# A change to a kernel

A Trainium2 kernel in raw Bass. Each change is traced through the code before it is run; then its result is given, and at the end why.

## The inputs

From the reference program:

~~~python
D_MODEL = 1024
BATCH = 1
SEQ = 256
DEPTH = 2
CHUNK = 64
N_A_LAYERS = max(1, DEPTH // 2)
N_B_LAYERS = DEPTH - N_A_LAYERS
N_HEADS = 16
HEAD_DIM = D_MODEL // N_HEADS
Q_BLOCK = 128
CONV_K = 31
N_EXPERTS = 16
N_GROUPS = 4
EXPERTS_PER_GROUP = N_EXPERTS // N_GROUPS
TOP_K = 2
D_EXPERT = D_MODEL
MOE_BLOCK = 256
ALPHA = (2.0 * DEPTH) ** 0.25
BETA = (8.0 * DEPTH) ** -0.25
LN_EPS = 1e-5
kernel_name = "yoco_conformer_fox_grouped_moe_deepnorm"
_drawn_inputs = setup_inputs
def setup_inputs(seed: int = 0) -> dict:
    key = jax.random.key(seed)
    ks = jax.random.split(key, 32)
    D, H, F, E = D_MODEL, N_HEADS, D_EXPERT, N_EXPERTS
    f32 = jnp.float32
    def nrm(i, shape, scale):
        return jax.random.normal(ks[i], shape, f32) * scale
    w_kvf = jnp.concatenate([
        nrm(20, (D, D), D ** -0.5),
        nrm(21, (D, D), BETA * D ** -0.5),
        nrm(22, (D, H), 0.1 * D ** -0.5)], axis=1)
    return {
        "x": nrm(0, (BATCH, SEQ, D), 1.0),
        "c": nrm(1, (BATCH, D), 1.0),
        "w_ada": nrm(2, (DEPTH, D, 6 * D), 0.1 * D ** -0.5),
        "b_ada": nrm(3, (DEPTH, 6 * D), 0.01),
        "ln_mix_g": 1.0 + nrm(4, (DEPTH, D), 0.02),
        "ln_mix_b": nrm(5, (DEPTH, D), 0.02),
        "ln_ffn_g": 1.0 + nrm(6, (DEPTH, D), 0.02),
        "ln_ffn_b": nrm(7, (DEPTH, D), 0.02),
        "w_pw1": nrm(8, (N_A_LAYERS, D, 2 * D), D ** -0.5),
        "b_pw1": nrm(9, (N_A_LAYERS, 2 * D), 0.01),
        "w_dw": nrm(10, (N_A_LAYERS, CONV_K, 1, D), CONV_K ** -0.5),
        "b_dw": nrm(11, (N_A_LAYERS, D), 0.01),
        "conv_ln_g": 1.0 + nrm(12, (N_A_LAYERS, D), 0.02),
        "conv_ln_b": nrm(13, (N_A_LAYERS, D), 0.02),
        "w_pw2": nrm(14, (N_A_LAYERS, D, D), BETA * D ** -0.5),
        "b_pw2": nrm(15, (N_A_LAYERS, D), 0.01),
        "w_ada_kv": nrm(16, (D, 2 * D), 0.1 * D ** -0.5),
        "b_ada_kv": nrm(17, (2 * D,), 0.01),
        "w_kvf": w_kvf,
        "b_f": 1.0 + 4.0 * jax.random.uniform(ks[23], (H,), f32),
        "w_q": nrm(24, (N_B_LAYERS, D, D), D ** -0.5),
        "w_o": nrm(25, (N_B_LAYERS, D, D), BETA * D ** -0.5),
        "router_w": nrm(26, (D, E), D ** -0.5),
        "router_b": nrm(27, (E,), 0.01),
        "w_gate": nrm(28, (DEPTH, E, D, F), D ** -0.5),
        "w_up": nrm(29, (DEPTH, E, D, F), D ** -0.5),
        "w_down": nrm(30, (DEPTH, E, F, D), BETA * F ** -0.5),
    }
def setup_inputs(seed=0):
    import zlib
    import numpy as np
    out = dict(_drawn_inputs(seed))
    spreads = {}
    factors = {'b_pw1': 3.617, 'conv_ln_g': 3.615, 'b_ada_kv': 4.046}
    for name, (base, spread) in spreads.items():
        noise = np.random.default_rng([zlib.crc32(name.encode()), seed]).standard_normal(out[name].shape)
        drawn = base * np.exp(spread * noise) if base else spread * noise
        out[name] = __import__('jax').numpy.asarray(drawn.astype(out[name].dtype))
    for name, factor in factors.items():
        out[name] = (out[name] * factor).astype(out[name].dtype)
    return out
~~~

## The kernel

This version passes the check below. Parts that the changes do not touch are left out, as marked.

~~~python
import math
from contextlib import ExitStack
import concourse.bass as bass
from concourse import mybir
F32 = mybir.dt.float32
I32 = mybir.dt.int32
ALU = mybir.AluOpType
ACT = mybir.ActivationFunctionType
AX = mybir.AxisListType
P = 128
BANK = 512
SLOTS = 64
# ... lines 13 to 15 left out
def trunk_kernel(nc, x, c, w_ada, b_ada, ln_mix_g, ln_mix_b, ln_ffn_g, ln_ffn_b,
# ... lines 17 to 19 left out
    DEPTH, E, D, F = w_gate.shape
    SEQ = x.shape[1]
    TAPS = w_dw.shape[1]
    HEADS = b_f.shape[0]
    HD = D // HEADS
    GROUPS, PER = 4, 4
    TT = SEQ // P
    KD = D // P
    KH = KD // 2
    HALF = D // 2
    PAD = TAPS - 1
# ... lines 31 to 33 left out
    ROW_BA, ROW_BB, ROW_BDW, ROW_LNG, ROW_LNB, ROW_C = range(TAPS, TAPS + 6)
    NROWS = TAPS + 6
    ADA_G = 4
    L_ADA0_G0 = 0
    L_PW1 = L_ADA0_G0 + ADA_G
# ... lines 39 to 48 stand in the diff
    L_ADA1_G2 = L_ADA1_G1 + ADA_G
    L_WO = L_ADA1_G2 + ADA_G
# ... lines 51 to 69 left out
    with ctx:
        def sb(name, shape, dt=F32):
            return ctx.enter_context(nc.sbuf_tensor(name, shape, dt))
        def sem(name):
            return ctx.enter_context(nc.semaphore(name))
        ring = sb("ring", [P, RING, KH * D])
        xs = sb("xs", [P, TT, D])
        hs = sb("hs", [P, TT, D])
        hT = sb("hT", [P, KD, SEQ])
        work = sb("work", [P, 7168])
        modv = [sb(f"modv{l}", [P, 3, BANK]) for l in range(DEPTH)]
        modkv = sb("modkv", [P, 1, BANK])
        lnrows = sb("lnrows", [P, D])
        colv = sb("colv", [P, KD, NROWS])
        cact = sb("cact", [P, KD])
        crep = sb("crep", [P, KD, 32])
        rw = sb("rw", [P, KD, E])
        rbias = sb("rbias", [P, E])
        wf = sb("wf", [P, KD, HEADS])
        bf = sb("bf", [HEADS, 1])
        ident = sb("ident", [P, P])
        before = sb("before", [P, P])
# ... lines 92 to 99 stand in the diff
        eps = sb("eps", [P, 1])
        stats = sb("stats", [P, TT, 2, 6])
# ... lines 102 to 112 left out
        r_pos = sb("r_pos", [P, TT, E])
# ... lines 114 to 116 left out
        at = [0]
        def part(n, **kw):
# ... lines 119 to 133 stand in the diff
        colrows = part(D)
# ... lines 135 to 140 stand in the diff
        V = part(TT * D, to="p (t d) -> p t d", t=TT)
        fz = part(SEQ)
# ... lines 143 to 145 left out
        hflat = hs[:, :, :].rearrange("p t d -> p (t d)")
# ... lines 147 to 151 left out
        nmax = hflat[:, 1632:1664].rearrange("p (t h) -> p t h", t=TT)
        rsum = hflat[:, 1664:1696].rearrange("p (t h) -> p t h", t=TT)
# ... lines 154 to 163 stand in the diff
        out_done = sem("out_done")
        dchain = sem("dchain")
        cols_turned = sem("cols_turned")
        cols_copied = sem("cols_copied")
        c_acted = sem("c_acted")
        c_spread = sem("c_spread")
        ada_done = sem("ada_done")
        ada_added = sem("ada_added")
# ... lines 172 to 175 left out
        hT_copied = sem("hT_copied")
        u_mm = sem("u_mm")
# ... lines 178 to 183 stand in the diff
        var_done = sem("var_done")
        csd_ready = sem("csd_ready")
# ... lines 186 to 188 left out
        y_read = sem("y_read")
# ... lines 190 to 197 left out
        G_built = sem("G_built")
        X_summed = sem("X_summed")
        X_copied = sem("X_copied")
        X_turned = sem("X_turned")
        XT_copied = sem("XT_copied")
        gate_done = sem("gate_done")
        sil_ready = sem("sil_ready")
        up_done = sem("up_done")
        hh_ready = sem("hh_ready")
        hh_turned = sem("hh_turned")
        hhT_copied = sem("hhT_copied")
        GW_turned = sem("GW_turned")
        GWT_copied = sem("GWT_copied")
        down_done = sem("down_done")
        yb_copied = sem("yb_copied")
# ... lines 213 to 230 left out
        p_ready = sem("p_ready")
        p_turned = sem("p_turned")
# ... lines 233 to 240 stand in the diff
        @block.sync
        def _(sp):
            def load(index, source, turn=0):
                if isinstance(turn, int):
                    if index + 1 > RING:
                        sp.wait_ge(half_free, index + 1 - RING)
                else:
                    sp.wait_ge(half_free, turn + (index + 1 - RING))
                n = source.shape[-2]
                sp.dma_start(ring[:, index % RING, :].rearrange("p (k f) -> p k f", k=n),
                             source).then_inc(landed[index % RING], 16)
# ... lines 252 to 257 left out
            def load_experts(index, l):
                with sp.Fori(0, E // UNROLL) as turn:
                    for i in range(UNROLL):
                        e = turn * UNROLL + (l * E + i)
                        for m, w in enumerate((gate_h, up_h, down_h)):
# ... lines 263 to 276 stand in the diff
            load_wide(L_ADA1_G1, wide_ada[1][1])
            load_wide(L_ADA1_G2, wide_ada[1][2])
# ... lines 279 to 281 left out
        def _(pool):
            pool.memset(ident[:, :], 0.0).then_inc(consts, 1)
            pool.memset(before[:, :], 1.0).then_inc(consts, 1)
            pool.memset(upto[:, :], 1.0).then_inc(consts, 1)
            pool.memset(cmask[:, :], 0.0).then_inc(consts, 1)
            pool.memset(ones[:, :], 1.0).then_inc(consts, 1)
# ... lines 288 to 294 stand in the diff
            pool.wait_ge(consts, 10)
            pool.affine_select(out=ident[:, :], in_=ident[:, :], compare_op=ALU.not_equal, fill=1.0, base=0,
                               pattern=[[1, P]], channel_multiplier=-1).then_inc(consts, 1)
            pool.affine_select(out=before[:, :], in_=before[:, :], compare_op=ALU.is_gt, fill=0.0, base=0,
                               pattern=[[1, P]], channel_multiplier=-1).then_inc(consts, 1)
            pool.affine_select(out=upto[:, :], in_=upto[:, :], compare_op=ALU.is_ge, fill=0.0, base=0,
# ... lines 301 to 341 stand in the diff
                    act.wait_ge(h_turned, 4 * turned[0] + b + 1)
                    act.activation(hT[:, 2 * b:2 * b + 2, :], PS[:, b, :].rearrange("p (k t) -> p k t", k=2),
                                   ACT.Copy).then_inc(hT_copied, 1)
                turned[0] += 1
            norms = [0]
            def layer_norm_root():
                act.wait_ge(y_ready, norms[0] // TT + 1)
                for t in range(TT):
                    act.activation(hs[:, t, :], PS[:, 2 * t:2 * t + 2, :].rearrange("p b n -> p (b n)"),
                                   ACT.Copy).then_inc(y_read, 1)
                for t in range(TT):
                    act.wait_ge(ln_var, norms[0] + 1)
                    act.activation(rstd[:, t:t + 1], mv[:, t, 1:2], ACT.Sqrt, bias=eps[:, 0:1]).then_inc(ln_sd, 1)
                    norms[0] += 1
# ... lines 356 to 388 stand in the diff
            act.activation(crstd, PS[:, 5, 0:SEQ], ACT.Sqrt, bias=eps[:, 0:1]).then_inc(csd_ready, 1)
            act.wait_ge(cnorm_ready, 1)
            for k in range(KD):
                last = act.activation(hT[:, k, :], CV[:, k, :], ACT.Silu, bias=colv[:, k, ROW_LNB:ROW_LNB + 1],
                                      scale=colv[:, k, ROW_LNG:ROW_LNG + 1])
# ... lines 394 to 399 left out
            for b in range(4):
                act.wait_ge(k_done, 1)
                act.activation(KT[:, 2 * b:2 * b + 2, :], PS[:, 4 + b, :].rearrange("p (k t) -> p k t", k=2),
                               ACT.Copy).then_inc(k_copied, 1)
# ... lines 404 to 436 left out
        def _(pe):
            def quarter(index, k, n):
                return ring[:, index % RING, :].rearrange("p (k f) -> p k f", k=n)[:, k, :]
            def arrived(index, turn=None):
                rounds = index // RING
                if turn is None:
                    pe.wait_ge(landed[index % RING], 16 * (rounds + 1))
                else:
                    pe.wait_ge(landed[index % RING], turn * (16 * TURN // RING) + 16 * (rounds + 1))
            owed = [0]
            def behind(ins):
# ... lines 448 to 468 stand in the diff
                if n >= 2:
                    pe.wait_ge(spread_used, n - 1)
# ... lines 471 to 534 left out
            def moe(index, l):
# ... lines 536 to 545 left out
                pe.matmul(PS[:, B_UP, E:2 * E], ones[:, :], r_sel[:, 0, :], start=True, stop=False)
                pe.matmul(PS[:, B_UP, E:2 * E], before[:, :], r_sel[:, 1, :], start=False, stop=True)
# ... lines 548 to 616 stand in the diff
                last.then_inc(y_ready, 1)
# ... lines 618 to 624 stand in the diff
            last.then_inc(cols_turned, 1)
            pe.wait_ge(c_spread, 1)
            ada(L_ADA0_G0, 0)
            pe.wait_ge(ada_added, 1)
# ... lines 629 to 652 stand in the diff
                if k == 0:
                    behind(last)
            last.then_inc(mean_done, 1)
            pe.wait_ge(sq_ready, 1)
            for k in range(KD):
                last = pe.matmul(PS[:, 5, 0:SEQ], ones_d[:, :], hflat[:, k * SEQ:(k + 1) * SEQ],
                                 start=(k == 0), stop=(k == KD - 1))
# ... lines 660 to 665 stand in the diff
                    last = pe.matmul(PS[:, 2 * t + q, :], ones[0:1, :], brow[0:1, q * BANK:(q + 1) * BANK],
# ... lines 667 to 681 stand in the diff
            project_T(L_WK, 4, k_done)
            project(L_WV, 0, v_done)
# ... lines 684 to 711 left out
            def scores(h):
                b, r, hp = 4 + h % 2, HD * (h % 2), h // 2
                one_h = ident[0:HEADS, h:h + 1].to_broadcast([HEADS, P])
                for t in range(TT):
# ... lines 716 to 720 left out
                    last = pe.matmul(PS[:, b, o + n - P:o + n], ident[:, :], cmask[:, :], start=False, stop=True,
                                     skip_group_check=True)
# ... lines 723 to 739 left out
            for i in range(HEADS + 2):
                if i < HEADS:
                    scores(i)
                if 1 <= i <= HEADS:
# ... lines 744 to 751 stand in the diff
            norm_spreads(1, 0)
            spread_mod(modv[1], 4)
# ... lines 754 to 758 left out
        def _(dve):
# ... lines 760 to 771 left out
            def add_ada(tile, g, bank):
                adas[0] += 1
                dve.wait_ge(ada_done, adas[0])
                dve.scalar_tensor_tensor(out=tile[:, g, :], in0=tile[:, g, :], scalar=plus1[:, g:g + 1],
                                         in1=PS[:, bank, :], op0=ALU.add, op1=ALU.add).then_inc(ada_added, 1)
# ... lines 777 to 829 left out
            def moe(l):
# ... lines 831 to 852 left out
                dve.tensor_tensor(selg, selg, gb, ALU.mult).then_inc(sel_ready, 1)
# ... lines 854 to 864 left out
                for m in range(2, SEQ // SLOTS):
                    dst = r_n if m < SEQ // SLOTS - 1 else blocks_i
# ... lines 867 to 897 stand in the diff
            dve.wait_ge(consts, CONSTS)
            dve.wait_ge(cols_turned, 1)
# ... lines 900 to 918 stand in the diff
                    last = dve.scalar_tensor_tensor(out=CV[:, f, :], in0=U[:, f, j:j + SEQ], scalar=colv[:, f, j:j + 1],
                                                    in1=CV[:, f, :], op0=ALU.mult, op1=ALU.add)
# ... lines 921 to 928 stand in the diff
            dve.wait_ge(cen_ready, 1)
            dve.wait_ge(csd_ready, 1)
            link(dve.reciprocal(crstd, crstd))
# ... lines 932 to 942 stand in the diff
                for q in range(2):
                    dve.wait_ge(v_done, 1)
                    dve.tensor_copy(V[:, t, q * BANK:(q + 1) * BANK], PS[:, 2 * t + q, :]).then_inc(v_copied, 1)
# ... lines 946 to 948 left out
            dve.tensor_tensor(fe[0:HEADS, :], fe[0:HEADS, :], fz[0:HEADS, :], ALU.max).then_inc(fz_ready, 1)
# ... lines 950 to 955 left out
            dve.tensor_copy(ltok, PS[:, 0, 0:TT * HEADS].rearrange("p (t h) -> p t h", t=TT)).then_inc(ltok_copied, 1)
# ... lines 957 to 1006 left out
    shape = arrays["in_x_dram"].shape
# ... lines 1008 to 1011 left out
~~~

## The check

Each version is built for the chip and then run in the instruction-level simulator with its race detector on. The run must end, and the outputs must be finite and agree with the reference within bounds. A version can fail by a data race, a semaphore race, a deadlock, NaN or inf, wrong values, a read of memory that it has not written, or a refusal by the build. The simulator fills memory that was never written with NaN and refuses most reads of bytes that still belong to an earlier tile.

## Change 1, to the kernel above

~~~diff
--- before.py
+++ after.py
@@ -39,10 +39,10 @@
     L_ADA0_G1 = L_PW1 + 4
     L_ADA0_G2 = L_ADA0_G1 + ADA_G
     L_PW2 = L_ADA0_G2 + ADA_G
-    L_MOE0 = L_PW2 + 2
-    L_ADAKV = L_MOE0 + 6 * E
+    L_ADAKV = L_PW2 + 2
     L_ADA1_G0 = L_ADAKV + ADA_G
-    L_WK = L_ADA1_G0 + ADA_G
+    L_MOE0 = L_ADA1_G0 + ADA_G
+    L_WK = L_MOE0 + 6 * E
     L_WV = L_WK + 2
     L_WQ = L_WV + 2
     L_ADA1_G1 = L_WQ + 2
@@ -92,8 +92,7 @@
         upto = sb("upto", [P, P])
         ones = sb("ones", [P, P])
         ones_d = sb("ones_d", [P, P])
-        slot1 = sb("slot1", [P, SEQ])
-        slot1i = sb("slot1i", [P, SEQ], I32)
+        slot1 = sb("slot1", [P, SEQ + SLOTS])
         cmask = sb("cmask", [P, P])
         plus1 = sb("plus1", [P, 3])
         later = sb("later", [P, 2 * GROUPS, PER])
@@ -119,15 +118,14 @@
             a = work[:, at[0]:at[0] + n]
             at[0] += n
             return a.rearrange(kw["to"], **{k: v for k, v in kw.items() if k != "to"}) if kw else a
-        Xg = part(BANK)
-        XT = part(BANK, to="p (c s) -> p c s", c=KH)
-        sil = part(BANK)
-        hh = part(BANK)
-        hhT = part(BANK, to="p (c s) -> p c s", c=KH)
-        yb = part(BANK)
-        G = part(TT * SLOTS, to="p (t s) -> p t s", t=TT)
-        GW = part(TT * P, to="p (t q s) -> p t q s", t=TT, q=2)
-        GWT = part(SEQ)
+        Xg = [part(BANK) for _ in range(2)]
+        XT = [part(BANK, to="p (c s) -> p c s", c=KH) for _ in range(2)]
+        hh = [part(BANK) for _ in range(2)]
+        hhT = [part(BANK, to="p (c s) -> p c s", c=KH) for _ in range(2)]
+        yb = [part(BANK) for _ in range(2)]
+        G = [part(TT * SLOTS, to="p (t s) -> p t s", t=TT) for _ in range(2)]
+        GW = [part(TT * P, to="p (t q s) -> p t q s", t=TT, q=2) for _ in range(2)]
+        GWT = [part(SEQ) for _ in range(2)]
         at[0] = 0
         U = part(KD * (SEQ + PAD), to="p (k t) -> p k t", k=KD)
         CV = part(KD * SEQ, to="p (k t) -> p k t", k=KD)
@@ -135,6 +133,7 @@
         brow = part(D)
         SG = part(2 * SEQ, to="p (b t) -> p b t", b=2)
         crstd = part(SEQ)
+        tap = crstd
         at[0] = 0
         KT = part(KD * SEQ, to="p (k t) -> p k t", k=KD)
         QT = part(KD * SEQ, to="p (k t) -> p k t", k=KD)
@@ -154,10 +153,15 @@
         rinv = hflat[:, 1696:1728].rearrange("p (t h) -> p t h", t=TT)
         PS = ctx.enter_context(nc.psum_tensor("PS", [P, 8, BANK], F32))
         B_GATE, B_UP, B_Y, B_M = 4, 5, 6, 7
+        X_BANK, XT_BANK = (7, 5), (6, 4)
+        GATE_BANK, UP_BANK = (4, 6), (5, 7)
+        HT_BANK, GWT_BANK, DOWN_BANK = (4, 6), (5, 7), (5, 7)
         landed = [sem(f"landed{i}") for i in range(RING)]
         half_free = sem("half_free")
         consts = sem("consts")
-        small_in = sem("small_in")
+        colrows_in = sem("colrows_in")
+        mod0_in = sem("mod0_in")
+        later_in = sem("later_in")
         x_in = sem("x_in")
         rows_in = [sem(f"rows_in{l}") for l in range(DEPTH)]
         x_done = sem("x_done")
@@ -178,6 +182,9 @@
         sig_ready = sem("sig_ready")
         u_ready = sem("u_ready")
         conv_ready = sem("conv_ready")
+        diag_ready = sem("diag_ready")
+        diag_used = sem("diag_used")
+        pchain = sem("pchain")
         mean_done = sem("mean_done")
         cen_ready = sem("cen_ready")
         sq_ready = sem("sq_ready")
@@ -233,8 +240,15 @@
         pT_copied = sem("pT_copied")
         o_done = sem("o_done")
         o_copied = sem("o_copied")
+        CONV_DVE, CONV_PE, CONV_POOL = (0, 1, 2, 3, 4), (5, 6), (7,)
+        DVE_STEPS = (("u", 0), ("conv", 0), ("u", 1), ("conv", 1), ("u", 2), ("u", 3), ("conv", 2), ("u", 4),
+                     ("u", 5), ("conv", 3), ("u", 6), ("u", 7), ("conv", 4))
+        DIAGS = 16
+        def diag(n):
+            return hs[:, :, :].rearrange("p t d -> p (t d)")[:, (n % DIAGS) * P:(n % DIAGS + 1) * P]
         CONSTS = 17
-        SMALL = 16 * 23
+        COLROWS = 16 * 6
+        LATER = 16 * 13
         ROWS = 16 * 4
         SPREADS0 = 10
         block = ctx.enter_context(nc.Block())
@@ -263,14 +277,17 @@
                             for h in range(2):
                                 load(index + 6 * i + 2 * m + h,
                                      w[bass.ds(e, 1), h].rearrange("o p k f -> (o p) k f"), turn * TURN)
+            for r, w in ((0, w_dw[0, :, 0, :]), (ROW_BA, b_pw1.rearrange("o (r d) -> (o r) d", r=2)), (ROW_BDW, b_dw),
+                         (ROW_LNG, conv_ln_g), (ROW_LNB, conv_ln_b), (ROW_C, c)):
+                sp.dma_start(colrows[r:r + w.shape[0], :], w).then_inc(colrows_in, 16)
             load_wide(L_ADA0_G0, wide_ada[0][0])
             load_wide(L_PW1, wide_pw1)
             load_wide(L_ADA0_G1, wide_ada[0][1])
             load_wide(L_ADA0_G2, wide_ada[0][2])
             load_pair(L_PW2, pw2_h)
-            load_experts(L_MOE0, 0)
             load_wide(L_ADAKV, wide_kv)
             load_wide(L_ADA1_G0, wide_ada[1][0])
+            load_experts(L_MOE0, 0)
             load_pair(L_WK, wk_h)
             load_pair(L_WV, wv_h)
             load_pair(L_WQ, wq_h)
@@ -288,7 +305,8 @@
             pool.memset(ones_d[:, :], 1.0 / D).then_inc(consts, 1)
             pool.memset(plus1[:, :], 1.0).then_inc(consts, 1)
             pool.memset(eps[:, :], LN_EPS).then_inc(consts, 1)
-            pool.iota(slot1i[:, :], [[1, SEQ]], base=1, channel_multiplier=0).then_inc(consts, 1)
+            slot1i = work[:, 0:SEQ + SLOTS].bitcast(I32)
+            pool.iota(slot1i, [[1, SEQ + SLOTS]], base=1 - SLOTS, channel_multiplier=0).then_inc(consts, 1)
             for v in range(PER):
                 last = pool.memset(later[:, :, v:v + 1], float(PER - 1 - v))
             last.then_inc(consts, 1)
@@ -301,41 +319,52 @@
                                pattern=[[1, P]], channel_multiplier=-1).then_inc(consts, 1)
             pool.affine_select(out=cmask[:, :], in_=cmask[:, :], compare_op=ALU.is_ge, fill=MASKED, base=0,
                                pattern=[[-1, P]], channel_multiplier=1).then_inc(consts, 1)
-            pool.tensor_copy(slot1[:, :], slot1i[:, :]).then_inc(consts, 1)
+            pool.tensor_copy(slot1[:, :], slot1i).then_inc(consts, 1)
             pool.wait_ge(consts, CONSTS - 2)
             pool.memset(plus1[0:64, 0:1], 0.0).then_inc(consts, 1)
             pool.wait_ge(consts, CONSTS - 1)
             pool.memset(plus1[64:P, 1:2], 0.0).then_inc(consts, 1)
+            steps = 0
+            for f in CONV_POOL:
+                pool.wait_ge(u_ready, f + 1)
+                pool.wait_ge(cols_copied, 1)
+                pool.tensor_scalar(CV[:, f, :], U[:, f, 0:SEQ], colv[:, f, 0:1], colv[:, f, ROW_BDW:ROW_BDW + 1],
+                                   ALU.mult, ALU.add).then_inc(pchain, 1)
+                steps += 1
+                for j in range(1, TAPS):
+                    pool.tensor_scalar(tap[:, :], U[:, f, j:j + SEQ], colv[:, f, j:j + 1], None,
+                                       ALU.mult).then_inc(pchain, 1)
+                    pool.wait_ge(pchain, steps + 1)
+                    last = pool.tensor_tensor(CV[:, f, :], CV[:, f, :], tap[:, :], ALU.add)
+                    if j < TAPS - 1:
+                        last.then_inc(pchain, 1)
+                        pool.wait_ge(pchain, steps + 2)
+                    steps += 2
+                last.then_inc(conv_ready, 1)
             pool.wait_ge(spread_used, SPREADS0)
             for r, w in enumerate((ln_mix_g, ln_mix_b, ln_ffn_g, ln_ffn_b)):
                 pool.dma_start(lnrows[32 * r:32 * r + 1, :], w[1:2, :]).then_inc(rows_in[1], 16)
         @block.scalar
         def _(act):
+            def spread_bias(tile, w, n, signal):
+                for q in range(4):
+                    src = w.rearrange("(g q n) -> q g n", g=n, q=4)[q:q + 1]
+                    act.dma_start(tile[32 * q:32 * q + 32, :, :], src.to_broadcast([32, n, BANK])).then_inc(signal, 16)
+            spread_bias(modv[0], b_ada[0], 3, mod0_in)
             for t in range(TT):
                 act.dma_start(xs[:, t, :], x[0, t * P:(t + 1) * P, :]).then_inc(x_in, 16)
-            act.dma_start(colrows[0:TAPS, :], w_dw[0, :, 0, :]).then_inc(small_in, 16)
-            act.dma_start(colrows[ROW_BA:ROW_BB + 1, :], b_pw1.rearrange("o (r d) -> (o r) d", r=2)).then_inc(small_in, 16)
-            act.dma_start(colrows[ROW_BDW:ROW_BDW + 1, :], b_dw).then_inc(small_in, 16)
-            act.dma_start(colrows[ROW_LNG:ROW_LNG + 1, :], conv_ln_g).then_inc(small_in, 16)
-            act.dma_start(colrows[ROW_LNB:ROW_LNB + 1, :], conv_ln_b).then_inc(small_in, 16)
-            act.dma_start(colrows[ROW_C:ROW_C + 1, :], c).then_inc(small_in, 16)
-            for q in range(4):
-                for l in range(DEPTH):
-                    src = b_ada[l].rearrange("(g q n) -> q g n", g=3, q=4)[q:q + 1]
-                    act.dma_start(modv[l][32 * q:32 * q + 32, :, :], src.to_broadcast([32, 3, BANK])).then_inc(small_in, 16)
-                src = b_ada_kv.rearrange("(g q n) -> q g n", g=1, q=4)[q:q + 1]
-                act.dma_start(modkv[32 * q:32 * q + 32, :, :], src.to_broadcast([32, 1, BANK])).then_inc(small_in, 16)
-            act.dma_start(brow[0:1, :], b_pw2).then_inc(small_in, 16)
-            act.dma_start(rw[:, :, :], router_w.rearrange("(k p) e -> p k e", p=P)).then_inc(small_in, 16)
-            act.dma_start(rbias[:, :], router_b.rearrange("(o e) -> o e", o=1).to_broadcast([P, E])).then_inc(small_in, 16)
-            for r, w in enumerate((ln_mix_g, ln_mix_b, ln_ffn_g, ln_ffn_b)):
-                act.dma_start(lnrows[32 * r:32 * r + 1, :], w[0:1, :]).then_inc(rows_in[0], 16)
-            with nc.allow_non_contiguous_dma(reason="small"):
-                act.dma_start(wf[:, :, :], w_kvf[:, 2 * D:2 * D + HEADS].rearrange("(k p) e -> p k e", p=P)).then_inc(small_in, 16)
-                act.dma_start(bf[:, :], b_f.rearrange("(h o) -> h o", o=1)).then_inc(small_in, 16)
             act.wait_ge(consts, CONSTS)
             act.wait_ge(cols_copied, 1)
             act.activation(cact[:, :], colv[:, :, ROW_C], ACT.Silu).then_inc(c_acted, 1)
+            spread_bias(modv[1], b_ada[1], 3, later_in)
+            spread_bias(modkv, b_ada_kv, 1, later_in)
+            act.dma_start(brow[0:1, :], b_pw2).then_inc(later_in, 16)
+            act.dma_start(rw[:, :, :], router_w.rearrange("(k p) e -> p k e", p=P)).then_inc(later_in, 16)
+            act.dma_start(rbias[:, :], router_b.rearrange("(o e) -> o e", o=1).to_broadcast([P, E])).then_inc(later_in, 16)
+            act.dma_start(wf[:, :, :], w_kvf[:, 2 * D:2 * D + HEADS].rearrange("(k p) e -> p k e", p=P)).then_inc(later_in, 16)
+            act.dma_start(bf[:, :], b_f.rearrange("(h o) -> h o", o=1)).then_inc(later_in, 16)
+            for r, w in enumerate((ln_mix_g, ln_mix_b, ln_ffn_g, ln_ffn_b)):
+                act.dma_start(lnrows[32 * r:32 * r + 1, :], w[0:1, :]).then_inc(rows_in[0], 16)
             turned = [0]
             def copy_hT():
                 for b in (0, 2):
@@ -356,33 +385,59 @@
             def moe(l):
                 act.wait_ge(lmax_ready, l + 1)
                 act.activation(r_ex[:, :, :], r_ex[:, :, :], ACT.Exp).then_inc(lexp_ready, 1)
-                def block_of_slots():
-                    q1 = act.snap(n_act) + 1
-                    act.wait_ge(X_summed, q1)
-                    act.activation(Xg, PS[:, B_M, :], ACT.Copy).then_inc(X_copied, 1)
-                    act.wait_ge(gate_done, q1)
-                    act.activation(sil, PS[:, B_GATE, :], ACT.Silu).then_inc(sil_ready, 1)
-                    act.wait_ge(hh_turned, q1)
-                    act.activation(hhT.rearrange("p c s -> p (c s)"), PS[:, B_M, :], ACT.Copy).then_inc(hhT_copied, 1)
-                    act.wait_ge(down_done, q1)
-                    act.activation(yb, PS[:, B_Y, :], ACT.Copy).then_inc(yb_copied, 1)
-                    act.reg_add(n_act, n_act, 1)
+                def take_x(b, n):
+                    act.wait_ge(X_summed, n)
+                    act.activation(Xg[b], PS[:, X_BANK[b], :], ACT.Copy).then_inc(X_copied, 1)
+                def gate(b, n):
+                    act.wait_ge(gate_done, n)
+                    act.activation(hh[b], PS[:, GATE_BANK[b], :], ACT.Silu).then_inc(sil_ready, 1)
+                def take_result(b, n):
+                    act.wait_ge(hh_turned, n)
+                    act.activation(hhT[b].rearrange("p c s -> p (c s)"), PS[:, HT_BANK[b], :],
+                                   ACT.Copy).then_inc(hhT_copied, 1)
+                    act.wait_ge(down_done, n)
+                    act.activation(yb[b], PS[:, DOWN_BANK[b], :], ACT.Copy).then_inc(yb_copied, 1)
                 act.wait_ge(routed, l + 1)
                 with act.Fori(0, E) as e:
                     blocks = act.value_load(blocks_i[0:1, bass.ds(e, 1)], min_val=1, max_val=SEQ // SLOTS)
+                    with act.If(blocks > 2):
+                        with act.Fori(0, blocks - 2):
+                            n = act.snap(n_act) + 1
+                            take_x(0, n)
+                            gate(0, n)
+                            take_result(0, n)
+                            act.reg_add(n_act, n_act, 1)
+                    n = act.snap(n_act) + 1
+                    take_x(0, n)
                     with act.If(blocks > 1):
-                        with act.Fori(0, blocks - 1):
-                            block_of_slots()
-                    block_of_slots()
+                        take_x(1, n + 1)
+                    gate(0, n)
+                    with act.If(blocks > 1):
+                        gate(1, n + 1)
+                    take_result(0, n)
+                    with act.If(blocks > 1):
+                        take_result(1, n + 1)
+                        act.reg_add(n_act, n_act, 1)
+                    act.reg_add(n_act, n_act, 1)
             n_act = ctx.enter_context(act.register("blocks_act"))
             act.reg_mov(n_act, 0)
             copy_hT()
             for f in range(KD):
-                act.wait_ge(u_mm, 1)
+                act.wait_ge(u_mm, f + 1)
                 if f >= 2:
                     act.wait_ge(u_ready, f - 1)
                 act.activation(SG[:, f % 2, :], PS[:, f, SEQ:2 * SEQ], ACT.Sigmoid,
                                bias=colv[:, f, ROW_BB:ROW_BB + 1]).then_inc(sig_ready, 1)
+            for i, f in enumerate(CONV_PE):
+                for j in range(TAPS):
+                    n = i * TAPS + j
+                    if n >= DIAGS:
+                        act.wait_ge(diag_used, n - DIAGS + 1)
+                    act.activation(diag(n), ident[:, :], ACT.Copy, scale=colv[:, f, j:j + 1]).then_inc(diag_ready, 1)
+            for i, f in enumerate(CONV_PE):
+                act.wait_ge(diag_used, (i + 1) * TAPS)
+                act.activation(CV[:, f, :], PS[:, f, 0:SEQ], ACT.Identity,
+                               bias=colv[:, f, ROW_BDW:ROW_BDW + 1]).then_inc(conv_ready, 1)
             act.wait_ge(cen_ready, 1)
             act.activation(hflat, CV.rearrange("p k t -> p (k t)"), ACT.Square).then_inc(sq_ready, 1)
             act.wait_ge(var_done, 1)
@@ -448,21 +503,24 @@
                 if owed[0]:
                     ins.then_inc(half_free, owed[0])
                     owed[0] = 0
+            def ada_load(index, j, bank):
+                arrived(index + j)
+                for kk in range(2):
+                    k = 2 * j + kk
+                    for q in range(4):
+                        last = pe.matmul(PS[32 * q:32 * q + 32, bank, :], crep[:, k, :],
+                                         quarter(index + j, kk, 2)[:, q * BANK:(q + 1) * BANK],
+                                         start=(k == 0), stop=(k == KD - 1), tile_position=(0, 32 * q))
+                        if kk == q == 0:
+                            behind(last)
+                if j < ADA_G - 1:
+                    last.then_inc(half_free, 1)
+                else:
+                    last.then_inc(ada_done, 1)
+                    owed[0] = 1
             def ada(index, bank):
                 for j in range(ADA_G):
-                    arrived(index + j)
-                    for kk in range(2):
-                        k = 2 * j + kk
-                        for q in range(4):
-                            last = pe.matmul(PS[32 * q:32 * q + 32, bank, :], crep[:, k, :],
-                                             quarter(index + j, kk, 2)[:, q * BANK:(q + 1) * BANK],
-                                             start=(k == 0), stop=(k == KD - 1), tile_position=(0, 32 * q))
-                            if k == 0 and q == 0:
-                                behind(last)
-                    if j < ADA_G - 1:
-                        last.then_inc(half_free, 1)
-                last.then_inc(ada_done, 1)
-                owed[0] = 1
+                    ada_load(index, j, bank)
             spreads = [0]
             def spread_row(row, col=None):
                 n = spreads[0]
@@ -548,69 +606,93 @@
                 pe.matmul(PS[0:1, B_M, 0:E], ones[:, 0:1], r_sel[:, 0, :], start=True, stop=False)
                 pe.matmul(PS[0:1, B_M, 0:E], ones[:, 0:1], r_sel[:, 1, :], start=False,
                           stop=True).then_inc(pos_done, 1)
-                def block_of_slots(index, turn, final):
-                    q1 = pe.snap(n_pe) + 1
-                    pe.wait_ge(G_built, q1)
+                def gather(b, n):
+                    pe.wait_ge(G_built, n)
                     for t in range(TT):
                         for q in range(2):
-                            last = pe.matmul(PS[SLOTS * q:SLOTS * (q + 1), B_M, :], G[:, t, :],
+                            last = pe.matmul(PS[SLOTS * q:SLOTS * (q + 1), X_BANK[b], :], G[b][:, t, :],
                                              hs[:, t, q * BANK:(q + 1) * BANK], start=(t == 0),
                                              stop=(t == TT - 1), tile_position=(0, SLOTS * q),
                                              skip_group_check=True)
                     last.then_inc(X_summed, 1)
-                    pe.wait_ge(X_copied, q1)
+                    pe.wait_ge(X_copied, n)
                     for cc in range(KH):
-                        last = pe.transpose(PS[:, B_Y, cc * P:(cc + 1) * P], Xg[:, cc * P:(cc + 1) * P], ident[:, :])
+                        last = pe.transpose(PS[:, XT_BANK[b], cc * P:(cc + 1) * P], Xg[b][:, cc * P:(cc + 1) * P],
+                                            ident[:, :])
                     last.then_inc(X_turned, 1)
-                    pe.wait_ge(XT_copied, q1)
-                    def product(m, bank, stationary, done, free_previous):
-                        for h in range(2):
-                            arrived(index + 2 * m + h, turn)
-                            for kk in range(KH):
-                                for q in range(2):
-                                    last = pe.matmul(PS[SLOTS * q:SLOTS * (q + 1), bank, :],
-                                                     stationary[:, kk, SLOTS * h:SLOTS * (h + 1)],
-                                                     quarter(index + 2 * m + h, kk, KH)[:, q * BANK:(q + 1) * BANK],
-                                                     start=(h == 0 and kk == 0), stop=(h == 1 and kk == KH - 1),
-                                                     tile_position=(0, SLOTS * q), skip_group_check=True)
-                                    if free_previous and h == kk == q == 0:
-                                        last.then_inc(half_free, 1)
-                            if final and h == 0:
-                                last.then_inc(half_free, 1)
-                        last.then_inc(done, 1)
-                    product(0, B_GATE, XT, gate_done, False)
-                    product(1, B_UP, XT, up_done, final)
-                    pe.wait_ge(hh_ready, q1)
+                    pe.wait_ge(XT_copied, n)
+                def product(load, turn, bank, stationary, done, frees):
+                    for h in range(2):
+                        arrived(load + h, turn)
+                        for kk in range(KH):
+                            for q in range(2):
+                                last = pe.matmul(PS[SLOTS * q:SLOTS * (q + 1), bank, :],
+                                                 stationary[:, kk, SLOTS * h:SLOTS * (h + 1)],
+                                                 quarter(load + h, kk, KH)[:, q * BANK:(q + 1) * BANK],
+                                                 start=(h == 0 and kk == 0), stop=(h == 1 and kk == KH - 1),
+                                                 tile_position=(0, SLOTS * q), skip_group_check=True)
+                                if frees and h == kk == q == 0:
+                                    last.then_inc(half_free, frees)
+                    last.then_inc(done, 1)
+                def down(b, n, load, turn, frees):
+                    pe.wait_ge(hh_ready, n)
                     for cc in range(KH):
-                        last = pe.transpose(PS[:, B_M, cc * P:(cc + 1) * P], hh[:, cc * P:(cc + 1) * P], ident[:, :])
-                        if final and cc == 0:
-                            last.then_inc(half_free, 1)
+                        last = pe.transpose(PS[:, HT_BANK[b], cc * P:(cc + 1) * P], hh[b][:, cc * P:(cc + 1) * P],
+                                            ident[:, :])
+                        if frees and cc == 0:
+                            last.then_inc(half_free, frees)
                     last.then_inc(hh_turned, 1)
                     for t in range(TT):
-                        last = pe.transpose(PS[:, B_GATE, t * P:(t + 1) * P],
-                                            GW[:, t, :, :].rearrange("p q s -> p (q s)"), ident[:, :])
+                        last = pe.transpose(PS[:, GWT_BANK[b], t * P:(t + 1) * P],
+                                            GW[b][:, t, :, :].rearrange("p q s -> p (q s)"), ident[:, :])
                     last.then_inc(GW_turned, 1)
-                    pe.wait_ge(hhT_copied, q1)
-                    product(2, B_Y, hhT, down_done, False)
-                    pe.wait_ge(GWT_copied, q1)
-                    pe.wait_ge(yb_copied, q1)
+                    pe.wait_ge(hhT_copied, n)
+                    pe.wait_ge(GWT_copied, n)
+                    product(load, turn, DOWN_BANK[b], hhT[b], down_done, 0)
+                def combine(b, n, frees):
+                    pe.wait_ge(yb_copied, n)
                     for t in range(TT):
                         for q in range(2):
-                            last = pe.matmul(PS[:, 2 * t + q, :], GWT[SLOTS * q:SLOTS * (q + 1), t * P:(t + 1) * P],
-                                             yb[SLOTS * q:SLOTS * (q + 1), :], start=False, stop=False,
+                            last = pe.matmul(PS[:, 2 * t + q, :],
+                                             GWT[b][SLOTS * q:SLOTS * (q + 1), t * P:(t + 1) * P],
+                                             yb[b][SLOTS * q:SLOTS * (q + 1), :], start=False, stop=False,
                                              skip_group_check=True)
-                            if final and t == q == 0:
-                                last.then_inc(half_free, 1)
+                            if frees and t == q == 0:
+                                last.then_inc(half_free, frees)
+                def expert(index, turn, blocks):
+                    gate_w, up_w, down_w = index, index + 2, index + 4
+                    with pe.If(blocks > 2):
+                        with pe.Fori(0, blocks - 2):
+                            n = pe.snap(n_pe) + 1
+                            gather(0, n)
+                            product(gate_w, turn, GATE_BANK[0], XT[0], gate_done, 0)
+                            product(up_w, turn, UP_BANK[0], XT[0], up_done, 0)
+                            down(0, n, down_w, turn, 0)
+                            combine(0, n, 0)
+                            pe.reg_add(n_pe, n_pe, 1)
+                    n = pe.snap(n_pe) + 1
+                    gather(0, n)
+                    with pe.If(blocks > 1):
+                        gather(1, n + 1)
+                    product(gate_w, turn, GATE_BANK[0], XT[0], gate_done, 0)
+                    with pe.If(blocks > 1):
+                        product(gate_w, turn, GATE_BANK[1], XT[1], gate_done, 0)
+                    product(up_w, turn, UP_BANK[0], XT[0], up_done, 2)
+                    with pe.If(blocks > 1):
+                        product(up_w, turn, UP_BANK[1], XT[1], up_done, 0)
+                    down(0, n, down_w, turn, 2)
+                    with pe.If(blocks > 1):
+                        down(1, n + 1, down_w, turn, 0)
+                        combine(1, n + 1, 0)
+                        pe.reg_add(n_pe, n_pe, 1)
+                    combine(0, n, 2)
                     pe.reg_add(n_pe, n_pe, 1)
                 pe.wait_ge(routed, l + 1)
                 with pe.Fori(0, E // UNROLL) as turn:
                     for i in range(UNROLL):
                         blocks = pe.value_load(blocks_i[0:1, bass.ds(turn * UNROLL + i, 1)], min_val=1,
                                                max_val=SEQ // SLOTS)
-                        with pe.If(blocks > 1):
-                            with pe.Fori(0, blocks - 1):
-                                block_of_slots(index + 6 * i, turn, False)
-                        block_of_slots(index + 6 * i, turn, True)
+                        expert(index + 6 * i, turn, blocks)
                 for b in range(4):
                     last = pe.matmul(PS[:, b, :], ident[0:1, 1:2].to_broadcast([1, P]), hs[0:1, 0, 0:BANK],
                                      start=False, stop=True, skip_group_check=True)
@@ -618,7 +700,7 @@
             n_pe = ctx.enter_context(pe.register("blocks_pe"))
             pe.reg_mov(n_pe, 0)
             pe.wait_ge(consts, CONSTS)
-            pe.wait_ge(small_in, SMALL)
+            pe.wait_ge(colrows_in, COLROWS)
             for k in range(KD):
                 last = pe.transpose(PS[:, B_Y, k * 40:k * 40 + NROWS], colrows[0:NROWS, k * P:(k + 1) * P],
                                     ident[0:NROWS, 0:NROWS])
@@ -629,24 +711,29 @@
             spread_mod(modv[0], 1)
             spread_mod(modv[0], 0)
             turn_h()
-            for j in range(4):
-                arrived(L_PW1 + j)
-                for kk in range(2):
-                    k = 2 * j + kk
-                    for f in range(KD):
-                        for g in range(2):
+            for f in range(KD):
+                for g in range(2):
+                    for j in range(4):
+                        if f == g == 0:
+                            arrived(L_PW1 + j)
+                        for kk in range(2):
+                            k = 2 * j + kk
                             last = pe.matmul(PS[:, f, g * SEQ:(g + 1) * SEQ],
                                              quarter(L_PW1 + j, kk, 2)[:, g * D + f * P:g * D + (f + 1) * P],
-                                             hT[:, k, :], start=(k == 0 and g == 0), stop=(k == KD - 1),
-                                             skip_group_check=True)
-                if j < 3:
-                    last.then_inc(half_free, 1)
-            last.then_inc(u_mm, 1)
-            pe.wait_ge(sig_ready, 1)
-            pe.sem_inc(half_free, 1)
-            pe.wait_ge(u_ready, KD)
-            ada(L_ADA0_G1, 6)
-            ada(L_ADA0_G2, 7)
+                                             hT[:, k, :], start=(k == 0), stop=(k == KD - 1), skip_group_check=True)
+                            if f == KD - 1 and g == 1 and kk == 1 and j < 3:
+                                last.then_inc(half_free, 1)
+                last.then_inc(u_mm, 1)
+            owed[0] = 1
+            for i, f in enumerate(CONV_PE):
+                pe.wait_ge(u_ready, f + 1)
+                for j in range(TAPS):
+                    n = i * TAPS + j
+                    pe.wait_ge(diag_ready, n + 1)
+                    last = pe.matmul(PS[:, f, 0:SEQ], diag(n), U[:, f, j:j + SEQ], start=(j == 0), stop=(j == TAPS - 1))
+                    last.then_inc(diag_used, 1)
+            ada(L_ADA0_G1, 0)
+            ada(L_ADA0_G2, 1)
             pe.wait_ge(conv_ready, KD)
             for k in range(KD):
                 last = pe.matmul(PS[:, 4, 0:SEQ], ones_d[:, :], CV[:, k, :], start=(k == 0), stop=(k == KD - 1))
@@ -660,6 +747,7 @@
             last.then_inc(var_done, 1)
             pe.wait_ge(z_ready, 1)
             pe.wait_ge(ada_added, 3)
+            pe.wait_ge(later_in, LATER)
             project(L_PW2, 0)
             for t in range(TT):
                 for q in range(2):
@@ -667,15 +755,15 @@
                                      start=False, stop=True)
             last.then_inc(y_ready, 1)
             norm_spreads(0, 0)
+            pe.wait_ge(y_read, 2)
+            ada(L_ADAKV, 0)
+            ada(L_ADA1_G0, 1)
             spread_mod(modv[0], 4)
             spread_mod(modv[0], 3)
+            pe.wait_ge(ada_added, 5)
             turn_h()
             moe(L_MOE0, 0)
             norm_spreads(0, 1)
-            pe.wait_ge(y_read, 4)
-            ada(L_ADAKV, 0)
-            ada(L_ADA1_G0, 1)
-            pe.wait_ge(ada_added, 5)
             spread_mod(modkv, 1)
             spread_mod(modkv, 0)
             turn_h()
@@ -744,8 +832,9 @@
                     turn_probs(i - 1)
                 if i >= 2:
                     weigh(i - 2)
-            ada(L_ADA1_G1, 6)
-            ada(L_ADA1_G2, 7)
+                if i % 2 == 1 and i < HEADS:
+                    g, j = divmod(i // 2, ADA_G)
+                    ada_load((L_ADA1_G1, L_ADA1_G2)[g], j, 6 + g)
             pe.wait_ge(o_copied, HEADS)
             project(L_WO, 0, y_ready)
             pe.wait_ge(ada_added, 7)
@@ -867,31 +956,50 @@
                     link(dve.scalar_tensor_tensor(out=dst[:, :], in0=cnt, scalar=float(m * SLOTS), in1=r_n[:, :],
                                                   op0=ALU.is_gt, op1=ALU.add))
                 dve.sem_inc(routed, 1)
-                def block_of_slots(e, first_slot):
-                    q1 = dve.snap(n_dve) + 1
-                    slots = slot1[:, bass.ds(first_slot, SLOTS)]
+                def build(b, e, end_slot):
+                    slots = slot1[:, bass.ds(end_slot, SLOTS)]
                     for t in range(TT):
-                        dve.tensor_scalar(G[:, t, :], slots, r_pos[:, t, bass.ds(e, 1)], None, ALU.is_equal)
+                        dve.tensor_scalar(G[b][:, t, :], slots, r_pos[:, t, bass.ds(e, 1)], None, ALU.is_equal)
                     for t in range(TT):
                         for q in range(2):
-                            last = dve.tensor_scalar(GW[:, t, q, :], slots, r_pos[:, t, bass.ds(e, 1)],
+                            last = dve.tensor_scalar(GW[b][:, t, q, :], slots, r_pos[:, t, bass.ds(e, 1)],
                                                      r_w[:, t, bass.ds(e, 1)], ALU.is_equal, ALU.mult)
                     last.then_inc(G_built, 1)
-                    dve.wait_ge(X_turned, q1)
-                    dve.tensor_copy(XT.rearrange("p c s -> p (c s)"), PS[:, B_Y, :]).then_inc(XT_copied, 1)
-                    dve.wait_ge(sil_ready, q1)
-                    dve.wait_ge(up_done, q1)
-                    dve.tensor_tensor(hh, sil, PS[:, B_UP, :], ALU.mult).then_inc(hh_ready, 1)
-                    dve.wait_ge(GW_turned, q1)
-                    dve.tensor_copy(GWT, PS[:, B_GATE, 0:SEQ]).then_inc(GWT_copied, 1)
-                    dve.reg_add(n_dve, n_dve, 1)
+                def take_xT(b, n):
+                    dve.wait_ge(X_turned, n)
+                    dve.tensor_copy(XT[b].rearrange("p c s -> p (c s)"), PS[:, XT_BANK[b], :]).then_inc(XT_copied, 1)
+                def times_up(b, n):
+                    dve.wait_ge(sil_ready, n)
+                    dve.wait_ge(up_done, n)
+                    dve.tensor_tensor(hh[b], hh[b], PS[:, UP_BANK[b], :], ALU.mult).then_inc(hh_ready, 1)
+                def take_weights(b, n):
+                    dve.wait_ge(GW_turned, n)
+                    dve.tensor_copy(GWT[b], PS[:, GWT_BANK[b], 0:SEQ]).then_inc(GWT_copied, 1)
                 dve.wait_ge(routed, l + 1)
                 with dve.Fori(0, E) as e:
                     blocks = dve.value_load(blocks_i[0:1, bass.ds(e, 1)], min_val=1, max_val=SEQ // SLOTS)
+                    with dve.If(blocks > 2):
+                        with dve.Fori(0, blocks - 2) as j:
+                            n = dve.snap(n_dve) + 1
+                            build(0, e, (j + 1) * SLOTS)
+                            take_xT(0, n)
+                            times_up(0, n)
+                            take_weights(0, n)
+                            dve.reg_add(n_dve, n_dve, 1)
+                    n = dve.snap(n_dve) + 1
+                    build(0, e, blocks * SLOTS)
+                    take_xT(0, n)
                     with dve.If(blocks > 1):
-                        with dve.Fori(0, blocks - 1) as j:
-                            block_of_slots(e, j * SLOTS)
-                    block_of_slots(e, (blocks - 1) * SLOTS)
+                        build(1, e, (blocks - 1) * SLOTS)
+                        take_xT(1, n + 1)
+                    times_up(0, n)
+                    with dve.If(blocks > 1):
+                        times_up(1, n + 1)
+                    take_weights(0, n)
+                    with dve.If(blocks > 1):
+                        take_weights(1, n + 1)
+                        dve.reg_add(n_dve, n_dve, 1)
+                    dve.reg_add(n_dve, n_dve, 1)
             n_dve = ctx.enter_context(dve.register("blocks_dve"))
             dve.reg_mov(n_dve, 0)
             link(dve.memset(U[:, :, 0:PAD], 0.0))
@@ -900,19 +1008,20 @@
             dve.tensor_copy(colv[:, :, :], PS[:, B_Y, 0:KD * 40].rearrange("p (k r) -> p k r", r=40)[:, :, 0:NROWS]).then_inc(cols_copied, 1)
             dve.wait_ge(c_acted, 1)
             dve.tensor_copy(crep[:, :, :], cact[:, :].unsqueeze(2).to_broadcast([P, KD, 32])).then_inc(c_spread, 1)
-            dve.wait_ge(small_in, SMALL)
+            dve.wait_ge(mod0_in, 16 * 4)
             add_ada(modv[0], 0, 0)
             dve.wait_ge(x_in, 16 * TT)
             modulate()
             copy_hT()
             dve.wait_ge(cols_copied, 1)
-            for f in range(KD):
-                dve.wait_ge(sig_ready, f + 1)
-                dve.scalar_tensor_tensor(out=U[:, f, PAD:PAD + SEQ], in0=PS[:, f, 0:SEQ],
-                                         scalar=colv[:, f, ROW_BA:ROW_BA + 1], in1=SG[:, f % 2, :],
-                                         op0=ALU.add, op1=ALU.mult).then_inc(u_ready, 1)
-            dve.wait_ge(u_ready, KD)
-            for f in range(KD):
+            for step, f in DVE_STEPS:
+                if step == "u":
+                    dve.wait_ge(sig_ready, f + 1)
+                    dve.scalar_tensor_tensor(out=U[:, f, PAD:PAD + SEQ], in0=PS[:, f, 0:SEQ],
+                                             scalar=colv[:, f, ROW_BA:ROW_BA + 1], in1=SG[:, f % 2, :],
+                                             op0=ALU.add, op1=ALU.mult).then_inc(u_ready, 1)
+                    continue
+                dve.wait_ge(u_ready, f + 1)
                 link(dve.tensor_scalar(CV[:, f, :], U[:, f, 0:SEQ], colv[:, f, 0:1], colv[:, f, ROW_BDW:ROW_BDW + 1],
                                        ALU.mult, ALU.add))
                 for j in range(1, TAPS):
@@ -921,8 +1030,9 @@
                     if j < TAPS - 1:
                         link(last)
                 last.then_inc(conv_ready, 1)
-            add_ada(modv[0], 1, 6)
-            add_ada(modv[0], 2, 7)
+            add_ada(modv[0], 1, 0)
+            add_ada(modv[0], 2, 1)
+            dve.wait_ge(later_in, LATER)
             dve.wait_ge(conv_ready, KD)
             dve.wait_ge(mean_done, 1)
             dve.tensor_tensor(CV, CV, PS[:, 4, 0:SEQ].unsqueeze(1).to_broadcast([P, KD, SEQ]), ALU.subtract).then_inc(cen_ready, 1)
@@ -932,11 +1042,11 @@
             dve.tensor_tensor(CV, CV, crstd.unsqueeze(1).to_broadcast([P, KD, SEQ]), ALU.mult).then_inc(cnorm_ready, 1)
             close_sublayer()
             modulate()
+            add_ada(modkv, 0, 0)
+            add_ada(modv[1], 0, 1)
             copy_hT()
             moe(0)
             close_sublayer()
-            add_ada(modkv, 0, 0)
-            add_ada(modv[1], 0, 1)
             modulate()
             copy_hT()
             for t in range(TT):
~~~

### Trace

1. Hunks in order.
- Load indices: ADAKV and ADA1_G0 move ahead of MOE0. ADAKV=18, ADA1_G0=22, MOE0=26.
- `slot1` grows to 320 columns and the separate `slot1i` tensor goes.
- `work` parts: the MoE buffers are doubled, `sil` goes, and `tap = crstd` appears.
- New bank tables, split load semaphores, and `diag_ready`, `diag_used`, `pchain`; the convolution is split over three engines, with diagonals in `hs`.
- SP loads `colrows` and reorders the weight loads.
- Pool: `slot1i` becomes a view of `work`, and the convolution for f=7 is added.
- ACT: small DMAs move, MoE works on pairs, diagonals and the CV copies are added.
- PE: `ada_load`, paired experts, PW1 reordered to f outermost, convolution matmuls, ada banks 0/1, ADAKV/ADA1_G0 before MoE 0, ADA1_G1/G2 inside attention.
- DVE: paired MoE, `DVE_STEPS`, new waits, ada adds moved.

2. Space in `work` (7168 columns). MoE: five pairs of 512 give 5120, G adds 256 (5376), GW 512 (5888), GWT 512 (6400). Convolution: U 8·286=2288, CV 2048 (4336), colrows 1024 (5360), brow 1024 (6384), SG 512 (6896), crstd 256 (7152). Both fit. The standalone tensors shrink overall.

3. Does the new home of `slot1i` collide with anything early? `slot1i = work[:, 0:SEQ + SLOTS].bitcast(I32)` is columns 0..319. `pool.iota(slot1i, ...)` writes all of them, and `pool.tensor_copy(slot1[:, :], slot1i)` reads them later. After `at[0] = 0`, U is the first part, so U begins at column 0 with row length 286. `dve.memset(U[:, :, 0:PAD], 0.0)` with PAD=30 writes columns 0..29 for k=0, 286..315 for k=1, then 572 onwards. The first two ranges lie inside 0..319.

4. Is that memset ordered against Pool? The DVE text is `dve.reg_mov(n_dve, 0)`, then `link(dve.memset(U[:, :, 0:PAD], 0.0))`, then `dve.wait_ge(consts, CONSTS)`. By the line numbers, the hunk ends at old line 897 with the memset, and the consts wait is line 898. So the wait comes after the memset. In the other direction, Pool's waits before its iota and copy that are printed name only `consts`, and nothing printed has Pool wait on DVE's `dchain`. In the old kernel `slot1i` was a tensor of its own, so an early memset hurt nobody. The overview page of the Trainium skill states that engines run in parallel unless a semaphore stands between them. Here none does: the iota write and the memset write overlap on 60 columns of every partition, and the memset also overlaps the copy's read.

5. What would each order do? If the memset precedes the iota, the causal pads of U channels 0 and 1 hold integer bit patterns, -63..-34 and 223..252, when read as fp32. These negative int32 patterns read as fp32 are NaN, since -63 is 0xFFFFFFC1, and `U[:, f, j:j + SEQ]` for f=0 would take them in. If the memset falls between iota and copy, slot1 has zeros at columns 0..29 and 286..315. Only the order after the copy is harmless. The outcome depends on timing, but the unordered pair exists on every schedule. Lines 760 to 771 at the head of the DVE body are left out; the printed text places the consts wait only after the memset.

6. Other early writers in `work`: SP's colrows DMAs go to columns 4336..5359, disjoint from 0..319. brow at 5360 is also disjoint. Only the pads meet the view before `consts` reaches 17. U's main body is written long after DVE's consts wait, so that use closes.

7. Colrows count: the list has six entries, `COLROWS = 16 * 6`. Later: 4+4 bias pieces, then brow, rw, rbias, wf, bf, making 13, which matches `LATER = 16 * 13`. mod0 is 4. Each full total is awaited. Consts stays 17: the iota and copy each keep one increment.

8. The dropped `allow_non_contiguous_dma`: wf has runs of 16 contiguous floats like rw, which already stood outside the context. bf has a last dimension of one element. Whether the builder objects is not shown; this stays a small build risk.

9. Pool convolution, f=7: the init makes pchain 1, steps=1. j=1: tap makes 2, wait 2, add makes 3, wait 3, steps=3. j=2: 4 then 5. j=30: the tap gives 60, wait 60, the add signals `conv_ready`. `tap` is rewritten only after the preceding add was awaited. crstd is written by ACT after `var_done`, which follows conv_ready 8 (5+2+1). Closed.

10. Diagonals: 62 in 16 slots. n=16 waits diag_used 1, n=61 waits 46. PE waits `diag_ready` n+1. `hs` was consumed by `turn_h` before the PW1 matmuls, and ACT starts diagonals after u_mm 8. Bank 5 is reused after u_ready 6, bank 6 after 7. Ada banks 0 and 1 follow those waits as well.

11. DVE order: u0, conv0, u1, ..., u7, conv4. ACT's sigmoid f=7 waits u_ready 6, which u5 supplies. No cycle.

12. MoE pair, n and n+1: gather(1) waits its XT copy out of bank 4 before gate(0) writes bank 4. Up(0) in bank 5 follows X_copied for bank 5. Its first matmul frees two gate halves after gate(1) was issued, and the matmuls complete in program order. Frees total 2+2+2=6 per expert, matching six loads. With one block, the same calls release six. ACT, PE and DVE all add two to their counters in the pair case.

13. ADAKV and ADA1_G0 write banks 0 and 1 after `y_read` 2. PE waits `ada_added` 5 before `turn_h`, and DVE adds after `modulate`, whose spreads PE issued first. No cycle shows.

14. Weighing: the Pool view over columns 0..319 against the DVE pad memset is unordered on every schedule and sits at the start of the run. NaN in U's pads is a possible consequence on some timings, and a build objection to bf is a lesser possibility. The forecast is a data race reported between the iota or its copy and the U pad memset.

Verdict before the run: it fails with a data race (chance of passing: 6 in 100).

### Result

The version failed with a data race.

~~~text
RaceCondition: Single-core race (core 0)
WRITE(work) without proper synchronization with prior op WRITE(work) which is DVE instruction #1, but this WRITE is only synchronized with DVE instructions through #0.
Prior Instruction I-4782 : DVE Memset out=[dt.float32@work_set:[[7168, 128], [286, 8], [1, 30]]] mode=Const constant=0  update:S[dchain]++1
Current Instruction I-436 :  PL Iota out=[dt.int32@work_set:[[7168, 128], [1, 320]]] pattern=[[1, 320]] base=-63 channel_multiplier=0  update:S[consts]++1
~~~

## Trying a fix

Steps 3 to 5 already hold this fault: the current write is Pool's iota over columns 0 to 319, the prior one DVE's memset of eight 30-column pads 286 apart. Only `dchain` marks that memset. Moving it behind DVE's existing wait for `CONSTS` orders it after the iota and the copy.

~~~diff
--- before.py
+++ after.py
@@ -1003,6 +1003,6 @@
             n_dve = ctx.enter_context(dve.register("blocks_dve"))
             dve.reg_mov(n_dve, 0)
+            dve.wait_ge(consts, CONSTS)
             link(dve.memset(U[:, :, 0:PAD], 0.0))
-            dve.wait_ge(consts, CONSTS)
             dve.wait_ge(cols_turned, 1)
             dve.tensor_copy(colv[:, :, :], PS[:, B_Y, 0:KD * 40].rearrange("p (k r) -> p k r", r=40)[:, :, 0:NROWS]).then_inc(cols_copied, 1)
~~~

All 17 `consts` increments are Pool's, and the iota and copy are among them, so the full count puts both before the memset. Pool reaches 17 without needing DVE, so no cycle arises. The pads still precede every `u_ready` increment, and no count or space changes. What remains is a second fault hidden so far, most likely in PSUM banks used by left-out lines, such as banks 6 and 7 during attention, or in the `bf` load. Chance of passing: 80 in 100.

The patched version passed the check.

The pass confirms that the memset behind `dve.wait_ge(consts, CONSTS)` leaves no reported race, and that no hidden fault appeared; the patched version was not run on a chip. The patch cures the fault and keeps the whole change. It gives up only the overlap of the memset with Pool's setup. By the printed layout, moving the `slot1i` view to columns with no early writer, such as those of `CV`, would keep that overlap (not run). The forecast's doubts about PSUM banks 6 and 7 were a guess at left-out lines.

## Why change 1 failed

The deciding rule comes from the message: a write needs a synchronization that covers another engine's earlier write to the same bytes, and here `dchain`, on which only DVE waits, gives Pool's iota none. Formerly the separate `slot1i` tensor kept the early memset harmless.

The Trainium skill's architecture overview calls unsynchronized concurrent access a real hazard, so the results on a chip could be wrong (not run).

The trace in hindsight. The trace's forecast was right. Step 4 decided it, and step 3 gave the overlap. Recounted: 30 + 30 = 60 columns; values -63 to -34 and 223 to 252; `work` use 6400 and 7152 of 7168; 13 later loads; `pchain` 60 at the last tap. Step 5 noted that the head of the DVE body is left out, and the message's `DVE instruction #1` against `#0` confirms the missing order. Step 8's build doubt is settled: the failing version reached the simulator, and the patched version keeps the `bf` load outside the context and passes. The closings of steps 9 to 13 are consistent with the pass, which proves nothing about a chip.

To carry over. When a scratch tensor becomes a view of a shared arena, compare its columns with every other read or write of the arena that could run while the view is in use, including small pad memsets issued before the startup wait, and find what orders each overlapping pair in which at least one side writes.
